# A change to a kernel

A Trainium2 kernel in Tile. Each change is traced through the code before it is run; then its result is given, and at the end why.

## The inputs

From the reference program:

~~~python
D_MODEL = 1024
BATCH = 1
SEQ = 256
DEPTH = 2
N_BRANCH = 4
HEAD_DIM = 64
BRANCH_WIDTH = D_MODEL // N_BRANCH
N_HEADS = BRANCH_WIDTH // HEAD_DIM
NORM_EPS = 1e-6
RW_DECAY_LORA = 64
RW_AAA_LORA = 64
RW_GATE_LORA = 128
RW_DECAY_SCALE = 0.606531
RW_LN_EPS = 64e-5
SB_BLOCK = 128
RET_CHUNK = 128
RET_GN_EPS = 1e-5
ROPE_BASE = 10000.0
CONV_WIDTH = 31
CONV_LN_EPS = 1e-5
D_FF = 2816
N_EXPERTS = 8
TOP_K = 2
D_FF_EXPERT = 1408
MOE_BLOCK = 256
RW_IN = 3 * BRANCH_WIDTH + RW_DECAY_LORA + RW_AAA_LORA + RW_GATE_LORA
SB_IN = 3 * BRANCH_WIDTH
RET_IN = 4 * BRANCH_WIDTH
CONV_IN = 2 * BRANCH_WIDTH
N_IN = RW_IN + SB_IN + RET_IN + CONV_IN
MIX_SPLITS = [RW_IN, RW_IN + SB_IN, RW_IN + SB_IN + RET_IN]
RW_SPLITS = [BRANCH_WIDTH, 2 * BRANCH_WIDTH, 3 * BRANCH_WIDTH,
             3 * BRANCH_WIDTH + RW_DECAY_LORA, 3 * BRANCH_WIDTH + RW_DECAY_LORA + RW_AAA_LORA]
DEPTH_2 = 1
N_HEADS_2 = 8
N_KV_GROUPS = 2
GROUP_SIZE = N_HEADS_2 // N_KV_GROUPS
CMP_STRIDE = 16
def setup_inputs(seed=0):
    out = dict(first_inputs(seed))
    for name, value in second_inputs(seed + 1).items():
        if name != "x":
            out[name + "_2"] = value
    return out
def setup_inputs(seed=0):
    import zlib
    import numpy as np
    out = dict(_drawn_inputs(seed))
    spreads = {}
    factors = {'rw_w2': 3.013,
     'rw_k_k': 15.136,
     'rw_ln_b': 8.0,
     'sb_q_norm': 3.072,
     'sb_k_norm': 2.737,
     'conv_b': 7.087,
     'conv_ln_b': 8.0,
     'q_norm_gain_2': 8.0,
     'k_norm_gain_2': 8.0,
     'cmp_b1_2': 8.0,
     'lru_ba_2': 64.0,
     'lru_bx_2': 45.236,
     'rel_bias_2': 5.845}
    for name, (base, spread) in spreads.items():
        noise = np.random.default_rng([zlib.crc32(name.encode()), seed]).standard_normal(out[name].shape)
        drawn = base * np.exp(spread * noise) if base else spread * noise
        out[name] = __import__('jax').numpy.asarray(drawn.astype(out[name].dtype))
    for name, factor in factors.items():
        out[name] = (out[name] * factor).astype(out[name].dtype)
    return out
~~~

## The kernel

This version passes the check below. Parts that the changes do not touch are left out, as marked.

~~~python
import math
from contextlib import ExitStack
import numpy as np
import concourse.bass as bass
import concourse.tile as tile
from concourse import mybir
F32 = mybir.dt.float32
F32R = mybir.dt.float32r
I32 = mybir.dt.int32
AF = mybir.ActivationFunctionType
OP = mybir.AluOpType
AX = mybir.AxisListType
PSUM = bass.MemoryType.PSUM
DRAM = bass.MemoryType.DRAM
P = 128
T = 256
LL = (0, 512)
BEHIND = ((386, 47), (390, 56), (406, 164), (416, 177), (670, 277), (676, 302), (684, 311), (688, 366), (700, 411))
BEHIND_2 = ((124, 139), (170, 192), (180, 241), (186, 288), (248, 476), (260, 530))
D = 1024
KC = 8
NEG = -1e30
_C = {}
def _constants():
    s = np.arange(P)[:, None]
    t = np.arange(P)[None, :]
    f = np.float32
    same = (s // 64) == (t // 64)
    lt = (s < t).astype(f)
    d = np.arange(P) % 64
    tt = np.arange(T)
    mix = {}
    mix["reset"] = np.broadcast_to((tt % 64 != 0).astype(f), (P, T))
    mix["mq"] = (same & (s <= t)).astype(f)
    mix["mk"] = (same & (s < t)).astype(f)
    mix["l1t"] = ((s // 2 == t // 2) & (t % 2 == 1) & (s % 2 == 0)).astype(f)
    for m in (2, 4, 8, 16, 32):
        mix[f"lv{m}"] = ((s // (2 * m) == t // (2 * m)) & ((s // m) % 2 == 1) & ((t // m) % 2 == 0)).astype(f)
    mix["id64"] = (np.arange(P)[:, None] % 64 == np.arange(64)[None, :]).astype(f)
    mix["ntri"] = np.where(s >= t, -1.0, 0.0).astype(f)
    mix["lt"] = lt
    mix["neg"] = np.where(s < t, 0.0, NEG).astype(f)
    perm = np.zeros((P, P), f)
    perm[np.arange(P), (np.arange(P) // 64) * 64 + (d + 32) % 64] = 1.0
    mix["perm"] = perm
    inv = (10000.0 ** (-np.arange(0, 64, 2, dtype=np.float64) / 64)).astype(f)
    ang = (tt[None, :].astype(f) * inv[d % 32][:, None]).astype(np.float64)
    mix["cos"] = np.cos(ang).astype(f)
    mix["sin"] = (np.sin(ang) * np.where(d < 32, -1.0, 1.0)[:, None]).astype(f)
    mix["le"] = (s <= t).astype(f)
    lg = np.log(1.0 - 2.0 ** (-5.0 - np.arange(4)))
    pos = np.arange(2)[None, :, None] * P + np.arange(P)[:, None, None]
    mix["gs"] = (np.exp(-pos * lg) * 0.125).reshape(P, 8)
    mix["gt"] = np.exp(pos * lg).reshape(P, 8)
# ... lines 55 to 68 stand in the diff
            o += v.shape[1]
        res[g] = np.ascontiguousarray(np.concatenate([np.asarray(v, f) for v in blocks.values()], axis=1))
    dist = 255 - np.arange(384)
    n = np.maximum(dist, 0)
    nf = np.maximum(n, 1).astype(f)
    large = 16 + (np.log(nf / f(16)) / f(math.log(128 / 16)) * f(16)).astype(np.int32)
    large = np.minimum(large, 31)
    bucket = np.where(n < 16, n, large)
    line = np.zeros((33, 384), f)
# ... lines 78 to 85 left out
def build(tc, I, out, dbg=None, upto=99):
    nc = tc.nc
    V, S, G = nc.vector, nc.scalar, nc.gpsimd
    dma = nc.sync.dma_start
    es = ExitStack()
    nosync = mybir.DependencyInfo(mybir.DependencyClass.NoSync, mybir.DependencyReason.DATA)
    def dump(name, ap):
        if dbg is not None and name in dbg:
            nc.gpsimd.dma_start(out=dbg[name], in_=ap)
    cp = es.enter_context(tc.tile_pool(name="cp", bufs=1))
    wp = es.enter_context(tc.tile_pool(name="wp", bufs=4))
    pp = es.enter_context(tc.tile_pool(name="pp", bufs=4, space=PSUM))
    dp = es.enter_context(tc.tile_pool(name="dp", bufs=1, space=DRAM))
    rec = [None]
    class Recorded:
        def __getattr__(self, name):
            def call(*a, **k):
                i = getattr(nc.tensor, name)(*a, **k)
                if rec[0] is not None:
                    rec[0].append(i)
                return i
            return call
    TE = Recorded()
    def behind_fill(chain, fill, places):
        for c, f in places:
# ... lines 111 to 116 stand in the diff
        if chain:
            k = id(b)
            if k in last_in and last_in[k][0] is b:
                tc.add_manual_dep(i.ins, last_in[k][1].ins.name, nosync, reason="bank order")
            last_in[k] = (b, i)
        return i
    ap_ = es.enter_context(tc.tile_pool(name="acts", bufs=1))
    ctile = {}
    late = {}
    def cload(g, pool, eng):
        ctile[g] = pool.tile(list(_CONST[g].shape), F32, name=g)
        eng.dma_start(out=ctile[g], in_=I[g])
    def C(k):
        g, o, n = _C[k]
        return ctile[g][:, o:o + n]
# ... lines 132 to 137 left out
    def loaded_rows(pool, items, name, eng, hold=lambda i: i):
        n = sum(r for _, _, r in items)
        rows = pool.tile([P, P], F32, name=name + "r", tag=name + "r", bufs=1)
        if n < P:
            hold(V.memset(rows, 0.0))
        o, where = 0, {}
        for key, src, r in items:
            where[key] = (o, r)
            if src.shape[-1] == 64:
                for hf in range(2):
                    eng.dma_start(out=rows[o:o + r, hf * 64:hf * 64 + 64], in_=src)
            else:
                eng.dma_start(out=rows[o:o + r, :], in_=src)
            o += r
        return rows, n, where, name
    def turned_columns(loaded, hold=lambda i: i):
        rows, n, where, name = loaded
# ... lines 155 to 157 left out
        hold(V.tensor_copy(out=cols[:, 0], in_=ps[:, :n]))
# ... lines 159 to 165 left out
        S.copy(out=hi, in_=src)
        V.tensor_sub(out=lo, in0=src, in1=hi)
    def wsplit(raw, k, n, perm=False):
        with tc.high_priority(offset=HP[0]):
            return wsplit_(raw, k, n, perm)
    HP = [0, 0]
    more = {"pool": None, "raw": 0, "split": 0, "few": 0, "lead": 0}
    turn = {"raw": 0, "split": 0}
    lead = {"n": 0, "ops": (), "hold": (), "late": None}
    behind = []
    def slot(kind, shapes):
# ... lines 177 to 180 left out
        at = min(more["lead"], own)
        if t_ < at or t_ >= at + 3:
            t_ -= 3 * (t_ >= at)
            return [more["pool"].tile(sh, dt, name=nm, tag=f"{nm}x{t_}", bufs=1) for nm, sh, dt in shapes]
        return [wp.tile(sh, dt, name=nm, tag=nm, bufs=3) for nm, sh, dt in shapes]
    def spare(pool, raw, split_, lead=0):
        more.update(pool=pool, raw=raw, split=split_, few=0, lead=lead)
        turn.update(raw=0, split=0)
    def wsplit_(raw, k, n, perm):
# ... lines 190 to 200 left out
        else:
            a = S.copy(out=h, in_=raw)
            i = V.tensor_sub(out=o, in0=raw, in1=h)
            if lead["n"]:
                lead["n"] -= 1
                if lead["late"] and not lead["n"]:
                    tc.add_manual_dep(i.ins, lead["late"].ins.name, nosync, reason="choice first")
                for x, y in zip((a, i), lead["ops"]):
                    tc.add_manual_dep(x.ins, y.ins.name, nosync, reason="activations first")
                for r in lead["hold"]:
                    tc.add_manual_dep(r.ins, i.ins.name, nosync, reason="first half first")
                lead["hold"] = ()
            if behind:
                tc.add_manual_dep(i.ins, behind.pop().ins.name, nosync, reason="norm first")
        return h, o
    def wload(src, k, n, rows=False, pinned=False):
        with tc.high_priority(offset=HP[1]):
            return wload_(src, k, n, rows, pinned)
    def wload_(src, k, n, rows, pinned):
# ... lines 220 to 227 left out
        elif rows:
# ... lines 229 to 235 left out
    def wstream(W, c0, cn, K, perm=False, rows=False, raw=None, pre=None):
        if raw is not None:
# ... lines 238 to 241 left out
        for k0 in range(0, K, per):
            kn = min(per, K - k0)
            rs = slice(k0 * P, (k0 + kn) * P)
            src = [W[rs, a:a + w] for a, w in c0] if isinstance(c0, list) else W[rs, c0:c0 + cn]
            raw = pre.pop(0) if pre else wload(src, kn, cn, rows)
# ... lines 247 to 249 left out
                h, o = wsplit(raw[:, k1:k1 + ks], ks, cn, perm)
                yield k0 + k1, ks, h, o
    def dense(W, c0, cn, K, act, jobs, perm=False, rows=False, raw=None, pre=None):
        kth = lambda a, kc: a[kc // 2][:, kc % 2] if isinstance(a, list) else a[:, kc]
        res, regions = [], []
        cur, used = None, 512
# ... lines 256 to 262 stand in the diff
                used += T
            else:
# ... lines 265 to 271 stand in the diff
                    used += n
                res.append((cur, aps))
        first = {}
        for k0, ks, h, o in wstream(W, c0, cn, K, perm, rows, raw, pre):
            for kk in range(ks):
                kc = k0 + kk
                ah, al = kth(act[0], kc), kth(act[1], kc)
                for b, isfirst, kind, off, n, ap, j in regions:
                    if kind == "T":
                        ps = ((h[:, kk, off:off + n], ah), (h[:, kk, off:off + n], al), (o[:, kk, off:off + n], ah))
                    else:
                        x0, x1 = ah[:, j * P:(j + 1) * P], al[:, j * P:(j + 1) * P]
                        ps = ((x0, h[:, kk, off:off + n]), (x0, o[:, kk, off:off + n]), (x1, h[:, kk, off:off + n]))
                    for q, (a, m) in enumerate(ps):
                        st = kc == 0 and q == 0
                        i = TE.matmul(ap, a, m, start=st and isfirst, stop=kc == K - 1 and q == 2, skip_group_check=True)
                        if st:
                            if isfirst:
                                first[id(b)] = i
                            else:
                                tc.add_manual_dep(i.ins, first[id(b)].ins.name, nosync, reason="bank order")
        return [r[1] for r in res], [r[0] for r in res]
    def inv_sqrt(pool, sums, n, mul, add, nm):
        st = pool.tile([P, 2, n], F32, name=nm, tag=nm, bufs=2)
        if mul is None:
# ... lines 297 to 299 left out
        G.tensor_tensor(out=st[:, 1], in0=st[:, 0], in1=mhalf.to_broadcast([P, n]), op=OP.pow)
        return st[:, 1]
    def tok_scale(pool, sq, ns, mul, add, nm):
        b_ = bank()
        for q, x in enumerate(sq):
            for j in range(2):
                mm(b_, b_[:, j:j + 1], x[:, j * P:(j + 1) * P], ones[:, 0:1], start=q == 0 and j == 0, stop=q == ns - 1, chain=q == 0)
# ... lines 307 to 310 left out
        V.tensor_copy(out=rb, in_=r.unsqueeze(2).to_broadcast([P, 2, P]))
        b_ = bank()
# ... lines 313 to 316 left out
        b_ = bank()
# ... lines 318 to 328 left out
        V.tensor_copy(out=rb[:w, :nt].rearrange("p a h d -> p (a h) d"), in_=r[:w].unsqueeze(2).to_broadcast([w, 2 * nt, 64]))
        b_ = bank()
# ... lines 331 to 333 left out
    def norm(gain, pool, tag, bufs, room=(), ahead=400, halves=False):
        early = [], []
        sums = None
        for q in range(4):
# ... lines 338 to 344 left out
            with tc.high_priority(offset=ahead):
                sq = room[q] if room else pool.tile([P, 2, T], F32, name="nsq", tag=tag, bufs=bufs)
# ... lines 347 to 350 left out
            if halves and q == 1:
                for r in late["residuals"][2:]:
                    tc.add_manual_dep(r.ins, i2.ins.name, nosync, reason="first half first")
# ... lines 354 to 356 left out
        with tc.high_priority(offset=ahead):
            rs = tok_scale(ap_, [sums[:, 0], sums[:, 1]], 2, 1.0 / D, 1e-6, "nrm")
            rsb = ap_.tile([P, T], F32, name="nrsb", tag="nrsb")
            S.copy(out=rsb, in_=rs)
        def finish():
            for q in range(4):
                hf = room[q] if room else pool.tile([P, 2, T], F32, name="nhf", tag=tag, bufs=bufs)
                for c in range(2):
                    k = 2 * q + c
                    V.scalar_tensor_tensor(hf[:, c], xT[:, k], gain[:, k:k + 1], rsb, op0=OP.mult, op1=OP.mult)
                split(hf, hh[:, 2 * q:2 * q + 2], hl[:, 2 * q:2 * q + 2])
        late.update(early=early, rsb=rsb[:, None, :].to_broadcast([P, 2, T]), finish=finish)
        return hh, hl
    def ln_rows(mp, y, eps_v, nm):
        st = mp.tile([P, 4, 8], F32, name=nm + "st")
        V.tensor_reduce(out=st[:, 0], in_=y, axis=AX.X, op=OP.add)
        V.tensor_scalar(st[:, 0], st[:, 0], -1.0 / 64, None, op0=OP.mult)
        V.tensor_tensor(out=y, in0=y, in1=st[:, 0].unsqueeze(2).to_broadcast([P, 8, 64]), op=OP.add)
        sq = mp.tile([P, 8, 64], F32, name=nm + "sq", tag="lnsq")
        S.activation(out=sq, in_=y, func=AF.Square)
        V.tensor_reduce(out=st[:, 1], in_=sq, axis=AX.X, op=OP.add)
        r = inv_sqrt(mp, st[:, 1], 8, 1.0 / 64, eps_v, nm + "is")
        V.tensor_tensor(out=y, in0=y, in1=r.unsqueeze(2).to_broadcast([P, 8, 64]), op=OP.mult)
    def bc_rows(mp, src, n, nm):
        t_ = mp.tile([P, n], F32, name=nm)
        nc.gpsimd.dma_start(out=t_, in_=bass.AP(tensor=src.tensor, offset=src.offset, ap=[[0, P], [1, n]]))
        return t_
    fl = lambda a: a.rearrange("p a b -> p (a b)")
    TJ = [("T", 128 * c, 128) for c in range(4)]
    def run(g):
        for _ in g:
            pass
    def alternate(*gens):
        gens = list(gens)
        while gens:
            for g in list(gens):
                try:
                    next(g)
                except StopIteration:
                    gens.remove(g)
    def mix_layer(l):
        with ExitStack() as ls_:
            mg = ls_.enter_context(tc.tile_pool(name=f"mg{l}", bufs=1, reuse_waits="tile"))
            mp = ls_.enter_context(tc.tile_pool(name=f"mix{l}", bufs=1, reuse_waits="tile"))
# ... lines 401 to 406 stand in the diff
            cload("c_mix", mp, nc.sync if l == 0 else nc.gpsimd)
            wa = mp.tile([P, 256], F32, name="wa")
            nc.gpsimd.dma_start(out=wa[0:64], in_=I["rw_w2"][l])
            nc.gpsimd.dma_start(out=wa[64:128], in_=I["rw_a2"][l])
            g2 = mp.tile([P, 256], F32, name="g2")
# ... lines 412 to 417 left out
            for g in (1, 0):
                early = l == 1 and g == 1
                aps, bk = dense(W, g * 512, 512, KC, late["early"] if early else hact, TJ, pre=start["pre"][g] if l == 0 else None)
# ... lines 421 to 430 left out
                for c in range(4):
                    b = 4 * g + c
                    pt = pts[b // 2]
                    S.activation(out=pt[:, b % 2], in_=aps[c], func=AF.Copy, scale=omu[:, b:b + 1])
# ... lines 435 to 442 left out
            for b in range(2):
                S.activation(out=ls[:, b], in_=bw[:, b * T:(b + 1) * T], func=AF.Tanh, scale=0.5, bias=pc("w0", 1)[:, b:b + 1])
# ... lines 445 to 492 left out
            def solve(j):
# ... lines 494 to 515 left out
                for m in (2, 4, 8, 16, 32):
# ... lines 517 to 521 left out
                    r_ = t4("r_")
# ... lines 523 to 541 left out
                for c in range(2):
                    t0 = c * 64
                    b_ = bank()
                    for h in range(4):
                        b, r0 = h // 2, (h % 2) * 64
                        hs = slice(h * 64, (h + 1) * 64)
                        mm(b_, b_[r0:r0 + 64, b * 64:(b + 1) * 64], mu_[t0:t0 + 64, h, 0:64], br[t0:t0 + 64, j, hs], chain=True)
                    for b in range(2):
                        for lhs, rhs, s0 in ((br, mu_, True), (kr, vr, False)):
                            for par in range(2):
                                h, r0 = 2 * b + par, par * 64
                                hs = slice(h * 64, (h + 1) * 64)
# ... lines 554 to 637 left out
            def stick_in():
                _, bk = dense(W, 1024, 512, KC, hact, TJ)
# ... lines 640 to 642 left out
                _, bk = dense(W, 1536, 256, KC, hact, [("R", 0, 256)])
                S.copy(out=fl(svr), in_=bk[0])
            def conv_in():
                _, bk = dense(W, 2816, 512, KC, hact, TJ)
# ... lines 647 to 651 left out
            def retention_in():
                _, bk = dense(W, 1792, 512, KC, hact, TJ)
# ... lines 654 to 667 left out
            def big():
                return mg.tile([P, 512], F32, name="gth", tag="gth", bufs=13)
            def stick():
                gq = mp.tile([P, 1], F32, name="gq")
                V.tensor_scalar(gq, pc("sq"), 0.125, None, op0=OP.mult)
                for src, g_, tg in ((sq_, gq, "kk"), (sk_, pc("sk"), "bt")):
                    sq = tmp([P, 2, T], "ssq", tg)
# ... lines 675 to 694 left out
                with tc.high_priority(offset=1000):
                    for tm in sps:
                        lns.append(S.activation(out=tm, in_=tm, func=AF.Ln, bias=1.0))
                        tc.add_manual_dep(lns[-1].ins, e.ins.name, nosync, reason="one table")
                obs = []
                for hp in range(2):
                    for h in (2 * hp, 2 * hp + 1):
# ... lines 702 to 709 left out
                        tc.add_manual_dep(e.ins, lns[-1].ins.name, nosync, reason="one table")
# ... lines 711 to 726 left out
            def retention():
# ... lines 728 to 737 left out
                V.tensor_tensor(out=vv, in0=vv, in1=C("gs").unsqueeze(2).to_broadcast([P, 8, 64]), op=OP.mult)
                o = big().rearrange("p (a b) -> p a b", b=64)
                for hp in range(2):
# ... lines 741 to 751 left out
                    for par in range(2):
                        h, sc = 2 * hp + par, scs[par]
                        hs = slice(h * 64, (h + 1) * 64)
# ... lines 755 to 809 left out
            def gates(i):
                ths = []
                for g in range(2):
                    _, gb = dense(I["w_gate"][l, i], g * 512, 512, KC, hact, TJ)
                    for c in range(2):
                        th = mg.tile([P, 512], F32, name="gth", tag="gth", bufs=13)
                        S.activation(out=th, in_=gb[2 * c], func=AF.Tanh, scale=0.5)
                        ths.append(th)
                return ths
            def outputs(i, ths=None, merged=None):
                raw = wload(I["w_branch"][l, i], 2, 1024)
                res = []
                for g in range(2):
                    _, bb = dense(None, 0, 512, 2, branch[i], TJ, raw=raw[:, :, g * 512:(g + 1) * 512])
                    for c in range(2):
                        if ths is None:
                            res.append(mg.tile([P, 512], F32, name="gth", tag="gth", bufs=13))
# ... lines 827 to 830 left out
                        if merged is not None:
# ... lines 832 to 836 left out
            rec[0] = None
            behind_fill(chain, filler, BEHIND)
# ... lines 839 to 844 left out
            for g in range(2):
                _, gb = dense(I["w_gate"][l, 0], g * 512, 512, KC, hact, TJ)
                if g:
                    HP[0], HP[1] = 0, 0
                for c in range(2):
                    q = 2 * g + c
                    th = mg.tile([P, 512], F32, name="gth", tag="gth", bufs=13)
                    S.activation(out=th, in_=gb[2 * c], func=AF.Tanh, scale=0.5)
                    V.scalar_tensor_tensor(th, th, 1.0, raw0[q], op0=OP.add, op1=OP.mult)
# ... lines 854 to 863 stand in the diff
        late["residuals"] = (late.get("residuals", []) + [i])[-4:]
    def late_loads(pool):
        rows = loaded_rows(pool, [("cw", I["conv_w_2"].rearrange("k (a b) -> (k a) b", b=P), 16)]
                      + [(k, I[nm].rearrange("(a b) -> a b", b=P), 4) for k, nm in
                         (("cb", "conv_b_2"), ("ba", "lru_ba_2"), ("bx", "lru_bx_2"), ("lam", "lru_lambda_2"))]
                      + [("qn", I["q_norm_gain_2"].rearrange("(a b) -> a b", a=1), 1), ("kn", I["k_norm_gain_2"], 3),
# ... lines 870 to 876 left out
        return rows, rb, lin
    def late_constants(pool, loaded):
        rows, rb, lin = loaded
        pc2 = turned_columns(rows, pin)
        spl = cp.tile([P, 4], F32, name="spl")
        l1 = pool.tile([P, 4, 4], F32, name="l1")
        S.activation(out=l1[:, 0], in_=pc2("lam"), func=AF.Abs)
        S.activation(out=l1[:, 0], in_=l1[:, 0], func=AF.Exp, scale=-1.0)
        V.tensor_scalar(l1[:, 1], l1[:, 0], 2.0, None, op0=OP.add)
        V.reciprocal(out=l1[:, 1], in_=l1[:, 1])
        V.tensor_tensor(out=l1[:, 0], in0=l1[:, 0], in1=l1[:, 1], op=OP.mult)
        V.tensor_tensor(out=l1[:, 1], in0=l1[:, 0], in1=l1[:, 0], op=OP.mult)
# ... lines 889 to 892 left out
        V.tensor_tensor(out=l1[:, 2], in0=l1[:, 2], in1=l1[:, 0], op=OP.mult)
# ... lines 894 to 896 left out
        pin(V.tensor_copy(out=rbb, in_=rb.unsqueeze(2).to_broadcast([33, 8, P])))
        lines = dp.tile([P, 8, 384], F32, name="lines")
        late.update(pc2=pc2, spl=spl, lines=lines)
# ... lines 900 to 916 left out
    def nsa_qkv(np_, W, hact):
# ... lines 918 to 924 left out
        V.tensor_tensor(out=ck, in0=bk[0].rearrange("p (a b) -> p a b", b=T), in1=late["rsb"], op=OP.mult)
        V.tensor_tensor(out=k2[:, 0], in0=a2, in1=late["rsb"][:, 0], op=OP.mult)
# ... lines 927 to 929 left out
        (a0, a1), _ = dense(W, [(1024, 256), (1792, 24)], 280, KC, late["early"], [("T", 0, 128), ("R", 128, 152)])
        late["finish"]()
        V.tensor_tensor(out=k2[:, 1], in0=a0, in1=late["rsb"][:, 0], op=OP.mult)
# ... lines 933 to 938 left out
        V.tensor_scalar(brg, brg, 0.25, 0.25, op0=OP.mult, op1=OP.add)
        _, bk = dense(W, 0, 512, KC, hact, tj, perm=True)
# ... lines 941 to 943 left out
    def silu_gate(np_, W, c0, hact, name, perm):
        fl = lambda a: a.rearrange("p a b -> p (a b)")
        _, bk = dense(W, c0, 512, KC, hact, TJ, perm=perm)
# ... lines 947 to 952 left out
    def head_norm(np_, src, n, gains, mul):
        sq = np_.tile([P, 512], F32, name="hnsq", tag="hnsq", bufs=2)
        S.activation(out=sq[:, :n], in_=src, func=AF.Square)
# ... lines 956 to 958 left out
    def nsa(np_, q, k2, vs, ck, brg, bias, ncw2):
# ... lines 960 to 1024 left out
        for j in range(2):
            js = slice(j * P, (j + 1) * P)
            n = 7 if j == 0 else 15
            off = (P if j == 0 else 0) + 31
# ... lines 1029 to 1058 left out
            off = 0 if j else P
            pts = []
            for s_ in range(2):
                K_ = nk * P
                per = 512 // K_
                pt_ = np_.tile([P, 2, 8, P], F32, name="npt", tag=f"npt{s_}")
# ... lines 1065 to 1131 left out
        V.scalar_tensor_tensor(ri, ri, 1.0, uc, op0=OP.add, op1=OP.mult)
        a2 = np_.tile([P, 4, T], F32, name="la2", tag="lu")
        S.activation(out=a2, in_=ra, func=AF.Exp, scale=2.0)
        tn = np_.tile([P, 4, T], F32, name="ltn", tag="lbd")
        S.activation(out=tn, in_=ra, func=AF.Tanh, scale=-1.0)
        S.activation(out=ra, in_=ra, func=AF.Exp)
        V.scalar_tensor_tensor(tn, a2, 1.0, tn, op0=OP.add, op1=OP.mult)
        S.activation(out=tn, in_=tn, func=AF.Sqrt, scale=0.0625)
        V.tensor_tensor(out=ri, in0=ri, in1=tn, op=OP.mult)
# ... lines 1141 to 1144 left out
    def second():
        W = I["w_in_2"]
        with ExitStack() as ss_:
            gp = ss_.enter_context(tc.tile_pool(name="sg2", bufs=1, reuse_waits="tile"))
            np_ = ss_.enter_context(tc.tile_pool(name="nsa", bufs=1, reuse_waits="tile"))
# ... lines 1150 to 1165 left out
            box = {}
            def keep(k, g):
                box[k] = yield from g
            lg = keep("b", lru(np_, W, hact))
# ... lines 1170 to 1178 left out
            yb = box["b"]
# ... lines 1180 to 1189 left out
            for key, goff in (("b", 3864), ("a", 2840)):
                gate[key] = []
                for g in range(2):
                    _, gb = dense(W, goff + g * 512, 512, KC, hact, TJ)
# ... lines 1194 to 1198 left out
            behind_fill(chain, filler, BEHIND_2)
            mh = ap_.tile([P, KC, T], F32R, name="mh2", tag="acth", bufs=1)
            ml = ap_.tile([P, KC, T], F32R, name="ml2", tag="actl", bufs=1)
            for key, wname, act in (("b", "w_proj_b_2", (ybh, ybl)), ("a", "w_proj_a_2", (yah, yal))):
                for g in range(2):
                    _, bb = dense(I[wname], g * 512, 512, 4, act, TJ, rows=(key == "a"))
# ... lines 1205 to 1213 left out
            for j in range(2):
                for hf in range(2):
                    b_ = bank()
                    for c in range(4):
                        TE.transpose(b_[:, c * P:(c + 1) * P], xT[:, hf * 4 + c, j * P:(j + 1) * P], ident)
                    S.copy(out=xr[:, j, hf * 512:(hf + 1) * 512], in_=b_)
            ov = out[0].rearrange("(j p) d -> p j d", p=P)
            for g in range(2):
                (a0,), _ = dense(I["w_out_2"], g * 512, 512, KC, (mh, ml), [("R", 0, 512)])
# ... lines 1223 to 1226 left out
    def moe(gain):
        with ExitStack() as fs:
            fp = fs.enter_context(tc.tile_pool(name="moe", bufs=1, reuse_waits="tile"))
            own = 6, 2
            spare(fp, *own, 3)
            FE = 1408
            w13 = I["moe_w1"][0], I["moe_w3"][0]
            pre = [], []
            for n in range(own[0] + 2):
# ... lines 1236 to 1268 stand in the diff
                S.copy(out=part, in_=lg[:, :T])
                b_ = bank("mm")
                for j in range(2):
                    mm(b_, b_[:, j * 16:(j + 1) * 16], part[:, j * P:(j + 1) * P], C("mfold"))
                lv = b_[:, :32].rearrange("p (j c) -> p j c", c=16)
                L0, L1 = lv[:, :, 0:8], fp.tile([P, 2, 8], F32, name="L1")
                bc8 = lambda a: a.unsqueeze(2).to_broadcast([P, 2, 8])
                hot = fp.tile([P, 2, 2, 8], F32, name="hot")
                mx = fp.tile([P, 2, 2], F32, name="mx")
                t1 = fp.tile([P, 2, 8], F32, name="t1")
                ix = fp.tile([P, 2], F32, name="ix")
                for q, L in enumerate((L0, L1)):
                    V.tensor_reduce(out=mx[:, q], in_=L, axis=AX.X, op=OP.max)
                    V.tensor_tensor(out=t1, in0=L, in1=bc8(mx[:, q]), op=OP.is_equal)
                    V.tensor_tensor(out=t1, in0=t1, in1=io8, op=OP.mult)
                    V.tensor_reduce(out=ix, in_=t1, axis=AX.X, op=OP.min)
                    V.tensor_tensor(out=hot[:, q], in0=io8, in1=bc8(ix), op=OP.is_equal)
                    if q == 0:
                        V.scalar_tensor_tensor(L1, hot[:, q], -3e38, L0, op0=OP.mult, op1=OP.add)
                        rs = inv_sqrt(fp, lv[:, :, 8], 2, 1.0 / D, 1e-6, "mrs")
                msk = fp.tile([P, 2, 8], F32, name="msk")
                picked = V.tensor_tensor(out=msk, in0=hot[:, 0], in1=hot[:, 1], op=OP.add)
                b_ = bank("mm")
                m16 = msk.rearrange("p a b -> p (a b)")
                mm(b_, b_[:, 0:16], C("mlt"), m16, stop=False, chain=True)
                mm(b_, b_[:, 8:16], ones, msk[:, 0], start=False, chain=True)
                mm(b_, b_[:, 16:32], ones, m16, start=False, chain=True)
                pos = fp.tile([P, 2, 8], F32, name="pos")
# ... lines 1297 to 1316 stand in the diff
                V.tensor_scalar(ix, g12[:, 1], 1.0, None, op0=OP.add)
                V.reciprocal(out=g12[:, 0], in_=ix)
                V.tensor_tensor(out=g12[:, 1], in0=g12[:, 1], in1=g12[:, 0], op=OP.mult)
                V.tensor_tensor(out=gate, in0=hot[:, 0], in1=bc8(g12[:, 0]), op=OP.mult)
                V.tensor_tensor(out=t1, in0=hot[:, 1], in1=bc8(g12[:, 1]), op=OP.mult)
                V.tensor_tensor(out=gate, in0=gate, in1=t1, op=OP.add)
                V.tensor_scalar(gate, gate, 0.5, None, op0=OP.mult)
            def gather(e0, off, box, both=False):
                Q = fp.tile([P, 2, 2, P], F32R, name="Q", tag="Q")
                at = pos[:, :, e0:e0 + 2]
                if off:
                    pe_ = fp.tile([P, 2, 2], F32, name="pe_", tag="pe_", bufs=2)
                    V.tensor_scalar(pe_, at, float(-off), None, op0=OP.add)
                    at = pe_
                late["Q"] = V.tensor_tensor(out=Q, in0=C("iota")[:, None, None, :].to_broadcast([P, 2, 2, P]), in1=at.unsqueeze(3).to_broadcast([P, 2, 2, P]), op=OP.is_equal)
                pieces = [(q, x) for q in range(4) for x in range(2)]
                for q, x in sorted(pieces, key=lambda p: p[1]) if both else pieces:
                    b_ = bank()
                    for c in range(2):
                        kc = q * 2 + c
                        for j in range(2):
                            mm(b_, b_[:, c * T:(c + 1) * T], hr[x][:, j, kc * P:(kc + 1) * P], Q[:, j].rearrange("p a b -> p (a b)"), start=j == 0, stop=j == 1, chain=True)
                    dst = xg[:, x, 2 * q:2 * q + 2].rearrange("p k e t -> p (k e t)")
                    if both and x:
                        V.tensor_copy(out=dst, in_=b_)
                    else:
                        S.copy(out=dst, in_=b_)
                    yield
                Qf = Q.bitcast(F32)
                b_ = bank()
# ... lines 1347 to 1364 stand in the diff
                turned = []
                def turn_(c0, cn, th):
                    b_ = bank()
                    nb = cn // P
                    for c in range(nb):
                        TE.transpose(b_[:, c * P:(c + 1) * P], th[:, c * P:(c + 1) * P], ident)
                    f0 = c0 // P
                    split(b_[:, :cn].rearrange("p (a b) -> p a b", b=P), uh[:, f0:f0 + nb], ul[:, f0:f0 + nb])
                for c0 in range(0, FE, 512):
                    cn = min(512, FE - c0)
                    ((a_,),), _ = dense(w13[0][e], c0, cn, KC, xge, [("S", 0, cn)], pre=pre[0])
                    th = fp.tile([P, 512], F32, name="mth", tag="mth", bufs=3)
                    S.activation(out=th[:, :cn], in_=a_, func=AF.Tanh, scale=0.5)
                    V.scalar_tensor_tensor(th[:, :cn], th[:, :cn], 1.0, a_, op0=OP.add, op1=OP.mult)
                    if c0 == 0 and between:
                        between()
                    if turned:
                        turn_(*turned.pop())
# ... lines 1383 to 1389 stand in the diff
                    for kk in range(ks):
                        kc = k0 + kk
                        for hf in range(2):
                            cs = slice(hf * 512, (hf + 1) * 512)
                            for q, (x_, m_) in enumerate(((uh[:, kc], h[:, kk, cs]), (uh[:, kc], o[:, kk, cs]), (ul[:, kc], h[:, kk, cs]))):
# ... lines 1395 to 1400 stand in the diff
                    S.activation(out=y[:, 0, hs], in_=yb[hf], func=AF.Copy, scale=gs)
                    V.scalar_tensor_tensor(y[:, 1, hs], yb[hf], gs, y[:, 0, hs], op0=OP.mult, op1=OP.subtract)
                return y
            def scatter(parts):
                if not parts:
                    return
                for q in range(4):
                    b_ = bank()
                    for c in range(2):
                        cs = slice((2 * q + c) * P, (2 * q + c + 1) * P)
                        ps = [(y[:, x, cs], pt_) for y, pt_ in parts for x in range(2)]
                        for n, (y_, pt_) in enumerate(ps):
# ... lines 1413 to 1421 stand in the diff
                ready, steps = [], None
                if i == 0 or e == 7:
                    ready, pending = pending, []
# ... lines 1425 to 1448 stand in the diff
    ones = cp.tile([P, P], F32, name="ones")
    V.memset(ones, 1.0)
    smallc = cp.tile([P, 8], F32, name="smallc")
    V.memset(smallc, -0.5)
    mhalf = smallc[:, 0:1]
    xT = cp.tile([P, KC, T], F32, name="xT")
    start = {}
    def rows_turned(src, q):
        ps = bank()
        for c in range(2):
            for j in range(2):
                k = (2 * q + c) * P
                TE.transpose(ps[:, c * T + j * P:c * T + (j + 1) * P], src[j][k // 512][:, k % 512:k % 512 + P], ident)
        return ps
    def first_norm(mg, mp):
        half = lambda: [[mg.tile([P, 512], F32, name="gth", tag="gth", bufs=13) for _ in range(2)] for _ in range(2)]
        x_rows, h_rows = half(), half()
# ... lines 1466 to 1468 left out
        grows = loaded_rows(mp, [("nm", r128(I["norm_mix"]), 16), ("nf", r128(I["norm_ffn"]), 16),
                                 ("ng", I["norm_gain_2"].rearrange("(a b) -> a b", b=P), 8)], "pcg", nc.scalar)
        start["pre"] = {1: [wload(I["w_in"][0, k * P:(k + 4) * P, 512:1024], 4, 512) for k in (0, 4)],
# ... lines 1472 to 1476 left out
        V.tensor_tensor(out=xs[:, 0], in0=xs[:, 0], in1=xs[:, 1], op=OP.add)
        rs = inv_sqrt(mp, xs[:, 0], 2, 1.0 / D, 1e-6, "xis")
        for a in range(2):
            for j in range(2):
                i = V.tensor_scalar(h_rows[j][a], x_rows[j][a], rs[:, j:j + 1], None, op0=OP.mult)
        behind.append(i)
        start["gains"] = turned_columns(grows)
        hh, hl = ap_.tile([P, KC, T], F32R, name="hh", tag="acth", bufs=1), ap_.tile([P, KC, T], F32R, name="hl", tag="actl", bufs=1)
# ... lines 1485 to 1502 left out
    gains = lambda *a: start["gains"](*a)
    for l in range(2):
# ... lines 1505 to 1509 left out
        if l == 0:
            with ExitStack() as fs:
                fp = fs.enter_context(tc.tile_pool(name="ffn", bufs=2, reuse_waits="tile"))
# ... lines 1513 to 1515 left out
                first = {}
                F = 2816
                def down(f0, uh, ul):
                    for k0, ks, h, o in wstream(I["ffn_w2"][0][f0 * P:(f0 + 2) * P], 0, 1024, 2):
                        for kk in range(ks):
                            kc = f0 + k0 + kk
                            a0, a1 = uh[:, k0 + kk], ul[:, k0 + kk]
                            for b in range(KC):
                                acc = accs[b // 2][:, (b % 2) * T:(b % 2 + 1) * T]
                                cs = slice(b * P, (b + 1) * P)
                                for q, (x_, m_) in enumerate(((h[:, kk, cs], a0), (h[:, kk, cs], a1), (o[:, kk, cs], a0))):
# ... lines 1527 to 1530 left out
                                    elif st:
                                        tc.add_manual_dep(i.ins, first[b // 2].ins.name, nosync, reason="bank order")
                ready = []
                for g0 in range(0, F, 512):
                    cn = min(512, F - g0)
                    jobs = [("T", 128 * c, 128) for c in range(cn // P)]
                    _, ba = dense(I["ffn_w1"][0], g0, cn, KC, hact if g0 else late["early"], jobs)
# ... lines 1538 to 1551 left out
                    ready = []
                    _, bb = dense(I["ffn_w3"][0], g0, cn, KC, hact, jobs)
# ... lines 1554 to 1603 left out
~~~

## The check

Each version is built for the chip and then run in the instruction-level simulator with its race detector on. The run must end, and the outputs must be finite and agree with the reference within bounds. A version can fail by a data race, a semaphore race, a deadlock, NaN or inf, wrong values, a read of memory that it has not written, or a refusal by the build. The simulator fills memory that was never written with NaN and refuses most reads of bytes that still belong to an earlier tile. Tile gives a tile its slot at its first write; tiles of one tag take their slots in the order in which the code first writes them, while other ready work may be reordered; a deadlock over slots is found when the kernel is built.

## Change 1, to the kernel above

~~~diff
--- before.py
+++ after.py
@@ -55,14 +55,15 @@
     ident = {"ident": (s == t), "bones": same}
     moe = {"mlt": lt, "iota": np.broadcast_to(np.arange(P, dtype=f), (P, P)),
            "io8": np.broadcast_to(np.tile(np.arange(8, dtype=f) - 8.0, 2), (P, 16)),
-           "mfold": np.arange(P)[:, None] % 32 == np.arange(16)[None, :], "col8": np.broadcast_to(np.arange(32) == 8, (P, 32))}
+           "mfold": np.arange(P)[:, None] % 32 == np.arange(16)[None, :]}
+    col = {"col8": np.broadcast_to(np.arange(32) == 8, (P, 32))}
     cm = np.zeros((P, 2, 16))
     for j in range(2):
         for c in range(15):
             cm[:, j, c] = (128 * j + np.arange(P) - (16 * c + 31)) >= 0
     nsa = {"cmask": cm.reshape(P, 32), "fold": np.arange(P)[:, None] % 32 == np.arange(32)[None, :]}
     res = {}
-    for g, blocks in (("c_id", ident), ("c_mix", mix), ("c_moe", moe), ("c_nsa", nsa)):
+    for g, blocks in (("c_id", ident), ("c_mix", mix), ("c_moe", moe), ("c_col", col), ("c_nsa", nsa)):
         o = 0
         for k, v in blocks.items():
             _C[k] = (g, o, v.shape[1])
@@ -111,6 +112,7 @@
             tc.add_manual_dep(chain[c].ins, fill[f].ins.name, nosync, reason="filled")
     def bank(tag="mx"):
         return pp.tile([P, 512], F32, name=tag, tag=tag, bufs=4)
+    into = ["mm"]
     last_in = {}
     def mm(b, ap, lhsT, rhs, start=True, stop=True, chain=False):
         i = TE.matmul(ap, lhsT, rhs, start=start, stop=stop, skip_group_check=True)
@@ -256,7 +258,7 @@
         for kind, off, n in jobs:
             if kind == "T":
                 if used + T > 512:
-                    cur, used = bank("mm"), 0
+                    cur, used = bank(into[0]), 0
                 ap = cur[:n, used:used + T]
                 regions.append((cur, used == 0, kind, off, n, ap, 0))
                 res.append((cur, ap))
@@ -265,7 +267,7 @@
                 aps = []
                 for j in range(2 if kind == "R" else 1):
                     if used + n > 512 or n == 512:
-                        cur, used = bank("mm"), 0
+                        cur, used = bank(into[0]), 0
                     ap = cur[:, used:used + n]
                     regions.append((cur, used == 0, kind, off, n, ap, j))
                     aps.append(ap)
@@ -401,6 +403,8 @@
             W = I["w_in"][l]
             pc = lambda k, half=0: start["pcd" if k == "dw" else "pcv"](k, l, 2, half)
             branch = {}
+            if l == 1:
+                router(mp)
             tmp = lambda shape, nm, tag: mp.tile(shape, F32, name=nm, tag=tag)
             t2 = lambda nm, tag=None: mp.tile([P, 2, T], F32, name=nm, tag=tag or nm)
             hact = first_norm(mg, mp) if l == 0 else norm(gains("nm", l, 2), mg, "gth", 13)
@@ -854,10 +858,41 @@
                     V.tensor_tensor(out=th, in0=merged[q], in1=th, op=OP.add)
                     split(th.rearrange("p (a b) -> p a b", b=T), mh[q], ml[q])
             for g in range(2):
+                rec[0] = filler = []
                 _, bb = dense(I["w_out"][l], g * 512, 512, KC, (mh, ml), TJ)
+                if g and l == 1:
+                    rec[0] = chain = []
+                    late["routed"] = r_ = {"lg": bank("mm"), "rows": [[bank()] for _ in range(2)]}
+                    half = [mg.tile([P, 512], F32, name="gth", tag="gth", bufs=13) for _ in range(4)]
+                    routed(r_, 0, [x.rearrange("p (a b) -> p a b", b=T) for x in half])
+                    for i in chain:
+                        tc.add_manual_dep(filler[60].ins, i.ins.name, nosync, reason="first half first")
+                rec[0] = None
                 for c in range(2):
                     residual(bb[2 * c], 4 * g + 2 * c)
             dump(f"xm{l}", xT)
+    def router(pool):
+        late["rt"] = rt = pool.tile([P, KC, 32], F32, name="rt")
+        G.memset(rt, 0.0)
+        nc.gpsimd.dma_start(out=rt[:, :, 0:8], in_=I["router"][0].rearrange("(k p) e -> p k e", p=P))
+        cload("c_col", pool, nc.gpsimd)
+    def routed(r_, hf, tiles):
+        lg, rows, rt = r_["lg"], r_["rows"], late["rt"]
+        gain = gains("nf", 1, 2)
+        hT, sq = tiles[:2], tiles[2:]
+        for q in range(2):
+            for c in range(2):
+                k = 4 * hf + 2 * q + c
+                S.activation(out=hT[q][:, c], in_=xT[:, k], func=AF.Copy, scale=gain[:, k:k + 1])
+            V.tensor_tensor(out=sq[q], in0=xT[:, 4 * hf + 2 * q:4 * hf + 2 * q + 2], in1=xT[:, 4 * hf + 2 * q:4 * hf + 2 * q + 2], op=OP.mult)
+            for c in range(2):
+                k = 4 * hf + 2 * q + c
+                for r, lhs, rhs in ((k % 4, rt[:, k], hT[q][:, c]), ((k + 2) % 4, C("col8"), sq[q][:, c])):
+                    mm(lg, lg[r * 32:r * 32 + 32, :T], lhs, rhs, start=k < 2, stop=k > 5, chain=True)
+        for q in range(2):
+            for c in range(2):
+                for j in range(2):
+                    TE.transpose(rows[j][hf][:, (2 * q + c) * P:(2 * q + c + 1) * P], hT[q][:, c, j * P:(j + 1) * P], ident)
     def residual(aps_banks, c2):
         xv = fl(xT[:, c2:c2 + 2])
         i = V.scalar_tensor_tensor(xv, aps_banks, 0.5, xv, op0=OP.mult, op1=OP.add)
@@ -1236,33 +1271,15 @@
                 c0, x, k = n // 4 * 512, n // 2 % 2, n % 2 * 4
                 pre[x].append(wload(w13[x][0, k * P:(k + 4) * P, c0:c0 + 512], 4, 512, pinned=True))
             xg = fp.tile([P, 2, KC, 2, P], F32R, name="xg")
-            hT = fp.tile([P, KC, T], F32, name="hT", tag="y", bufs=2)
+            hT = fp.tile([P, 4, T], F32, name="hT", tag="y", bufs=2)
             cload("c_moe", fp, nc.gpsimd)
-            rt = fp.tile([P, KC, 32], F32, name="rt")
-            G.memset(rt, 0.0)
-            nc.gpsimd.dma_start(out=rt[:, :, 0:8], in_=I["router"][0].rearrange("(k p) e -> p k e", p=P))
-            msq = [fp.tile([P, 2, T], F32, name="msq", tag="mth", bufs=3) for _ in range(3)]
+            router(fp)
             mu = fp.tile([P, 2, 11, P], F32R, name="mu")
             hr = [ap_.tile([P, 2, D], F32R, name=f"hr{x}", tag=t_, bufs=1) for x, t_ in enumerate(("acth", "actl"))]
-            lg = bank("mm")
-            rows = [[bank() for _ in range(2)] for _ in range(2)]
-            for q in range(4):
-                for c in range(2):
-                    k = 2 * q + c
-                    S.activation(out=hT[:, k], in_=xT[:, k], func=AF.Copy, scale=gain[:, k:k + 1])
-                sq = msq.pop() if msq else fp.tile([P, 2, T], F32, name="msq", tag="mth", bufs=3)
-                i = V.tensor_tensor(out=sq, in0=xT[:, 2 * q:2 * q + 2], in1=xT[:, 2 * q:2 * q + 2], op=OP.mult)
-                if q == 1:
-                    for r in late["residuals"][2:]:
-                        tc.add_manual_dep(r.ins, i.ins.name, nosync, reason="first half first")
-                for c in range(2):
-                    k = 2 * q + c
-                    for r, lhs, rhs in ((k % 4, rt[:, k], hT[:, k]), ((k + 2) % 4, C("col8"), sq[:, c])):
-                        mm(lg, lg[r * 32:r * 32 + 32, :T], lhs, rhs, start=k < 2, stop=k > 5, chain=True)
-                for c in range(2):
-                    k = 2 * q + c
-                    for j in range(2):
-                        TE.transpose(rows[j][k // 4][:, k % 4 * P:(k % 4 + 1) * P], hT[:, k, j * P:(j + 1) * P], ident)
+            lg, rows = late["routed"]["lg"], late["routed"]["rows"]
+            for x in rows:
+                x.append(bank())
+            routed(late["routed"], 1, [hT[:, 2 * q:2 * q + 2] for q in range(2)] + [fp.tile([P, 2, T], F32, name="msq", tag="mth", bufs=3) for _ in range(2)])
             io8 = C("io8").rearrange("p (a b) -> p a b", b=8)
             with tc.high_priority(offset=400):
                 part = fp.tile([P, T], F32, name="part")
@@ -1297,20 +1314,22 @@
                 V.scalar_tensor_tensor(pos, b_[:, 0:16].rearrange("p (a b) -> p a b", b=8), 1.0, msk, op0=OP.add, op1=OP.mult)
                 V.tensor_scalar(pos, pos, 1.0, None, op0=OP.subtract)
                 cnt = fp.tile([P, 2, 8], F32, name="cnt")
-                V.tensor_copy(out=cnt, in_=b_[:, 16:32].rearrange("p (a b) -> p a b", b=8))
-                V.tensor_tensor(out=cnt[:, 0], in0=cnt[:, 0], in1=cnt[:, 1], op=OP.add)
-                V.tensor_reduce(out=cnt[:, 1, 0:1], in_=cnt[:, 0], axis=AX.X, op=OP.max)
                 cnti = fp.tile([P, 1], I32, name="cnti")
-                V.tensor_copy(out=cnti, in_=cnt[:, 1, 0:1])
-                for j in range(2):
-                    for hf in range(2):
-                        hs = slice(hf * 512, (hf + 1) * 512)
+                counted = b_
+                lows = []
+                for hf in range(2):
+                    hs = slice(hf * 512, (hf + 1) * 512)
+                    for j in range(2):
                         S.activation(out=hr[0][:, j, hs], in_=rows[j][hf], func=AF.Copy, scale=rs[:, j:j + 1])
-                        i = V.scalar_tensor_tensor(hr[1][:, j, hs], rows[j][hf], rs[:, j:j + 1], hr[0][:, j, hs], op0=OP.mult, op1=OP.subtract)
-                        tc.add_manual_dep(i.ins, picked.ins.name, nosync, reason="choice first")
+                        lows.append(V.scalar_tensor_tensor(hr[1][:, j, hs], rows[j][hf], rs[:, j:j + 1], hr[0][:, j, hs], op0=OP.mult, op1=OP.subtract))
+                        tc.add_manual_dep(lows[-1].ins, picked.ins.name, nosync, reason="choice first")
             g12 = fp.tile([P, 2, 2], F32, name="g12")
             gate = fp.tile([P, 2, 8], F32, name="gate")
             def gates():
+                V.tensor_copy(out=cnt, in_=counted[:, 16:32].rearrange("p (a b) -> p a b", b=8))
+                V.tensor_tensor(out=cnt[:, 0], in0=cnt[:, 0], in1=cnt[:, 1], op=OP.add)
+                V.tensor_reduce(out=cnt[:, 1, 0:1], in_=cnt[:, 0], axis=AX.X, op=OP.max)
+                V.tensor_copy(out=cnti, in_=cnt[:, 1, 0:1])
                 V.tensor_sub(out=g12[:, 1], in0=mx[:, 1], in1=mx[:, 0])
                 V.tensor_tensor(out=g12[:, 1], in0=g12[:, 1], in1=rs, op=OP.mult)
                 S.activation(out=g12[:, 1], in_=g12[:, 1], func=AF.Exp)
@@ -1347,18 +1366,18 @@
                 for e in range(2):
                     for j in range(2):
                         TE.transpose(b_[:, e * T + j * P:e * T + (j + 1) * P], Qf[:, j, e], ident)
-                pt_ = fp.tile([P, 2, T], F32R, name="pt_", tag="pt_", bufs=2)
+                pt_ = fp.tile([P, 2, T], F32R, name="pt_", tag=f"pt_{off}", bufs=1 if off else 2)
                 S.copy(out=pt_.rearrange("p a b -> p (a b)"), in_=b_)
                 yield
                 b_ = bank()
                 for e in range(2):
                     for j in range(2):
                         mm(b_, b_[:, e:e + 1], Qf[:, j, e], gate[:, j, e0 + e:e0 + e + 1], start=j == 0, stop=j == 1, chain=True)
-                gs = fp.tile([P, 2], F32, name="gs", tag="gs", bufs=2)
+                gs = fp.tile([P, 2], F32, name="gs", tag=f"gs{off}", bufs=2)
                 V.tensor_copy(out=gs, in_=b_[:, 0:2])
                 box[:] = pt_, gs
                 yield
-            def ffn(e, gs, pre=(None, None), between=None, steps=None):
+            def ffn(e, gs, pre=(None, None), between=None, steps=None, other=None):
                 w2 = I["moe_w2"][0, e]
                 xge = xg[:, 0, :, e % 2], xg[:, 1, :, e % 2]
                 uh, ul = mu[:, 0], mu[:, 1]
@@ -1383,7 +1402,7 @@
                     ((c_,),), _ = dense(w13[1][e], c0, cn, KC, xge, [("S", 0, cn)], pre=pre[1])
                     V.tensor_tensor(out=th[:, :cn], in0=th[:, :cn], in1=c_, op=OP.mult)
                     turned.append((c0, cn, th))
-                yb = [bank(), bank()]
+                yb = [bank("mm" if other else "mx") for _ in range(2)]
                 for k0, ks, h, o in wstream(w2, 0, 1024, 11):
                     if k0 == 2:
                         turn_(*turned.pop())
@@ -1395,6 +1414,8 @@
                                 mm(None, yb[hf], x_, m_, start=kc == 0 and q == 0, stop=kc == 10 and q == 2)
                         if steps:
                             next(steps, None)
+                if other:
+                    other()
                 y = fp.tile([P, 2, D], F32R, name="y", tag="y", bufs=2)
                 for hf in range(2):
                     hs = slice(hf * 512, (hf + 1) * 512)
@@ -1413,9 +1434,30 @@
                             mm(b_, b_[:, c * T:(c + 1) * T], y_, pt_, start=n == 0, stop=n == len(ps) - 1, chain=True)
                     xv = xT[:, 2 * q:2 * q + 2].rearrange("p a b -> p (a b)")
                     V.tensor_tensor(out=xv, in0=b_, in1=xv, op=OP.add)
+            def beyond():
+                held = dict(more), dict(turn)
+                more["few"] = 1
+                with tc.If(full > P):
+                    into[0] = "mx"
+                    for e in range(8):
+                        if e % 2 == 0:
+                            box = []
+                            run(gather(e, P, box))
+                        y = ffn(e, box[1][:, e % 2:e % 2 + 1])
+                        scatter([(y, box[0][:, e % 2])])
+                into[0] = "mm"
+                more.update(held[0])
+                turn.update(held[1])
             now, nxt, pending = [], [], []
+            with tc.high_priority(offset=400):
+                first = gather(0, 0, now, True)
+                next(first)
+                for r in lows[1:]:
+                    tc.add_manual_dep(r.ins, late["Q"].ins.name, nosync, reason="slots first")
+                for _ in range(7):
+                    next(first)
             gates()
-            run(gather(0, 0, now, True))
+            run(first)
             lead.update(n=2, ops=(), hold=(), late=late["Q"])
             for e in range(8):
                 i = e % 2
@@ -1425,24 +1467,14 @@
                 if i and e < 7:
                     nxt = []
                     steps = gather(e + 1, 0, nxt)
-                y = ffn(e, now[1][:, i:i + 1], pre, lambda a=ready: scatter(a), steps)
+                if e == 7:
+                    full = nc.values_load(cnti[0:1, 0:1], min_val=0, max_val=T)
+                y = ffn(e, now[1][:, i:i + 1], pre, lambda a=ready: scatter(a), steps, beyond if e == 7 else None)
                 pending.append((y, now[0][:, i]))
                 if steps:
                     run(steps)
                     now = nxt
             scatter(pending)
-            full = nc.values_load(cnti[0:1, 0:1], min_val=0, max_val=T)
-            held = dict(more), dict(turn)
-            more["few"] = 1
-            with tc.If(full > P, preferred_fallthrough_block=False):
-                for e in range(8):
-                    if e % 2 == 0:
-                        box = []
-                        run(gather(e, P, box))
-                    y = ffn(e, box[1][:, e % 2:e % 2 + 1])
-                    scatter([(y, box[0][:, e % 2])])
-            more.update(held[0])
-            turn.update(held[1])
             spare(None, 0, 0)
     cload("c_id", cp, nc.sync)
     ident, bones = C("ident"), C("bones")
~~~

### Trace

1. Hunks in order.
- Constants: `col8` leaves `c_moe` for a new group `c_col` [128,32].
- `into = ["mm"]`; `dense` takes `bank(into[0])`.
- `mix_layer`, l==1: `router(mp)`; after the second `w_out` dense it takes `lg` ("mm") and two "mx" banks, four "gth" tiles, runs `routed(r_, 0)` and adds deps from `filler[60]` onto the chain.
- New `router` (rt, c_col) and `routed` (hT, sq, lg matmuls, transposes into `rows[j][hf]`).
- `moe`: hT halves to [P,4,T], `router(fp)` again, two more "mx" banks, `routed(.., 1)`.
- The cnt ops move into `gates()`; the hr loop order is swapped; `counted = b_` ("mm").
- `pt_` and `gs` tags depend on `off`; `ffn` gains `other`, and yb takes "mm" when it is set.
- The `If` moves into `beyond`, called inside `ffn(7)`; the first gather is split around `gates()`.

2. Constants. `_C["col8"]` is ("c_col",0,32) and `mfold` keeps its offset. `cload` reads `_CONST[g]` and `I[g]`; their construction is left out, and `res` is filled per group by the printed loop. `router` runs before each `C("col8")` use: mp's copy serves hf=0, fp's copy serves hf=1. `late["rt"]` is replaced before `routed(..,1)` reads it, so the closed pool mp is never read afterwards.

3. Does `routed(r_,0)` read updated xT? It reads k=0..3. `residual(bb[0],0)` and `residual(bb[2],2)` of g=0 are traced earlier and write xT[:,0:4]. The g=1 residuals write 4..7 before `moe` reads them. Both halves see the post-residual values.

4. lg accumulation, as (weight region k%4, col8 region (k+2)%4):
- k=0: regions 0 and 2, start. k=1: regions 1 and 3, start.
- k=2: 2 and 0. k=3: 3 and 1.
- k=4,5 accumulate; k=6,7 stop.
The Trainium skill, PSUM page, gives the zero region as bank × written quadrants, so each start clears only its own 32 partitions. `chain=True` keys on the same `lg` object in both halves, so the order carries over. Intervening matmuls use other banks, since lg stays live in pool `pp`.

5. "mm" slots at g=1, bufs=4. `dense` with TJ uses two banks (T=256, two jobs each): bb0 and bb2. With lg that makes 3. The g=0 banks are freed by their residuals, which the chain needs anyway. filler[0..59] first-write bb0 and bb2 (indices 0 and 6 of the 12 matmuls per kc), then lg follows, in code order. filler[60] is kc=5, first matmul, of 96. The chain depends on the g=0 residuals, rt, c_col and gth slots, and none of these needs filler[60] or later. No cycle arises on TensorE.

6. "gth" slots, bufs=13. At `w_out` the earlier gth tiles have been consumed into mh/ml, which dense reads from kc=0. With K=8, kc=6,7 use mh[3], whose split needs only gate work traced earlier. Four slots free without any dependence on filler[60].

7. "mx" slots. rows[0][0] and rows[1][0] are held from the mixer, and rows[·][1] are added in moe: 4 of 4, as in the old code. No `bank()` is traced between them in the printed lines; lines 1505–1509 are left out, and step 1's `gains("nf",1,2)` only looks up columns. With the new order, hf=0,j=0 frees rows[0][0] after hr[0] and lows[0]. The gather's `Q` needs pos, `C("iota")` and the "Q" tag, so `lows[1:]` waiting on `Q` closes no loop. The first gather bank waits on rows[0][0], released by lows[0], which is exempt from that dep. lows[1:] then run once Q is issued.

8. `counted` ("mm") stays live until `gates()`. gates depends on mx, rs and counted, not on any "mm" allocation. Live "mm" tiles there are lg (freed by `part`), the mfold bank and counted. `gates()` is traced before the `gs` matmuls because `first` has advanced only 8 yields (the xg pieces); the 9th yield is pt_ and the 10th reads `gate`. `cnti` is written before `values_load`.

9. `ffn(7)` and the `If`. yb takes two "mm" banks and accumulates before the If; its readers come after it. `between` for e=7 scatters `pending`, so earlier y tiles are read before the block. `steps` is None for e=7. Live across the If: yb (2 "mm"), `now`'s pt_0 and gs0, xT. Inside:
- `into[0]="mx"`, so dense uses "mx".
- Inner `ffn` has other=None, so its yb is "mx".
- Tags `pt_128` (bufs 1) and `gs128` leave pt_0 and gs0 untouched.
- xg and mu are overwritten, but expert 7's reads of both (w1/w3 dense, w2 matmuls) are traced earlier and nothing after the If reads them.

10. Are four "mx" slots enough inside? For c0=0: a_ is read by Tanh and the scalar_tensor_tensor, then freed; c_ is freed by the multiply. `turn_` takes one bank and frees it after `split`. In the w2 stage yb holds 2 and `turn_` at k0==2 takes a third. yb is first written at k0=0, before that bank, matching code order. Scatter takes one at a time after yb is read. The peak is 3 or 4, with no bank waiting on a later one.

11. `pt_128` with bufs=1. gather(e=2) writes the new pt_ after scatter(e=1), the last reader of the old one, which is traced before it. The "y" tag (bufs=2) inside is used serially. The outer `y` of e=7 is first written after the block, and no outer y is live across it.

12. Block ordering. The If is scheduled as a unit. The w2 matmuls of expert 7 precede it, and their weight slots are released by those matmuls. If the branch is taken, the block's matmuls and transposes write only "mx" banks, so the finished yb data persists. The scatters add into xT, and additions reordered around expert 7's scatter change rounding only. `more` and `turn` are restored after the block. `full` is bound before `beyond` is called.

13. Operands. The `cnt` copy is VectorE reading one PSUM input. `G.memset` targets SBUF. The rt and c_col loads are fp32 to fp32 on GpSimd. sq has both SBUF inputs at partition 0.

14. Space. mp gains 1024+128 bytes per partition. In fp, `pt_128` adds 2·256·4=2048, `gs128` a few padded bytes, and c_col offsets what c_moe lost. Tag y stays sized by y at 8192 bytes. The totals cannot be formed because the allocation lines are left out.

15. Weighing. No printed line gives a race, an unwritten read or a slot cycle. The riskiest new access is yb of expert 7 held in PSUM across the If, read afterwards; `into[0] = "mx"` together with `bank("mm" if other else "mx")` keeps the block off those banks. The remaining exposure is the extra 2 KiB in the moe pool and the 1.1 KiB in the mixer pool, then slot scheduling around the block. The forecast is a pass.

Verdict before the run: it passes the check (chance of passing: 66 in 100).

### Result

The version passed the check.

## Why change 1 passed

A near version deadlocked:

~~~text
DeadlockException: Deadlock detected!
Tile wh_8785 (needed by I-8787, InstTensorCopy from kernel.py::205) is waiting for a slot of tag 'wh' (without tag= or offset=, a tile's tag is its name) of pool 'wp' (bufs=3); all of that tag's slots are held by wh_8699, wh_8727, wh_8757.
If the tiles on a line above must be live at the same time, raise bufs= for their tag or give some of them another tag.
  line 1633, in kernel: with tile.TileContext(nc) as tc:
~~~

From that version to this one:

~~~diff
--- before.py
+++ after.py
@@ -18,5 +18,4 @@
 BEHIND = ((386, 47), (390, 56), (406, 164), (416, 177), (670, 277), (676, 302), (684, 311), (688, 366), (700, 411))
 BEHIND_2 = ((124, 139), (170, 192), (180, 241), (186, 288), (248, 476), (260, 530))
-BEHIND_1 = ((0, 40),)
 D = 1024
 KC = 8
@@ -860,4 +859,6 @@
                     split(th.rearrange("p (a b) -> p a b", b=T), mh[q], ml[q])
             for g in range(2):
+                rec[0] = filler = []
+                _, bb = dense(I["w_out"][l], g * 512, 512, KC, (mh, ml), TJ)
                 if g and l == 1:
                     rec[0] = chain = []
@@ -865,9 +866,7 @@
                     half = [mg.tile([P, 512], F32, name="gth", tag="gth", bufs=13) for _ in range(4)]
                     routed(r_, 0, [x.rearrange("p (a b) -> p a b", b=T) for x in half])
-                    rec[0] = filler = []
-                _, bb = dense(I["w_out"][l], g * 512, 512, KC, (mh, ml), TJ)
-                if rec[0] is not None:
-                    rec[0] = None
-                    behind_fill(chain, filler, BEHIND_1)
+                    for i in chain:
+                        tc.add_manual_dep(filler[60].ins, i.ins.name, nosync, reason="first half first")
+                rec[0] = None
                 for c in range(2):
                     residual(bb[2 * c], 4 * g + 2 * c)
~~~

The weakest place is the interleaving of `routed(r_, 0, ...)` with the second `w_out` `dense`. Both take "mm" banks. The deciding rule comes from the check's description of Tile, not from a skill page: tiles of one tag are first written in code order.

In the near version `routed` is traced before `dense`, so `lg`, first written by `chain[0]`, must precede both `dense` banks, first written by `filler[0]` and `filler[6]`. `BEHIND_1 = ((0, 40),)` makes `chain[0]` wait for `filler[40]` (40 = 3·12 + 4, so kc=3), which accumulates into the bank that `filler[0]` opens. That is a cycle.

The message names no "mm" tile, only wh_8785 waiting on tag 'wh' (bufs=3), held by wh_8699, wh_8727 and wh_8757. These are likely split weight tiles of the stalled `dense`: no matmul runs to release them, so the fourth finds no slot.

Here `dense` is traced before `bank("mm")` for `lg`, and the edge is reversed: `tc.add_manual_dep(filler[60].ins, i.ins.name, ...)` holds `filler[60]` (kc=5) behind the 16 chain instructions. Both `dense` banks are opened before `lg`, `lg` takes a slot freed by a g=0 `residual`, and no chain instruction needs `filler[60]`. The chip was not run.

The trace in hindsight. Step 5 decided it: `filler[0]` and `filler[6]` open the `dense` banks before `lg`, and the chain needs nothing from `filler[60]` on. Step 15 ranked `yb` across the `If` as riskiest, while the near run failed at the interleaving of step 5.

Steps 2, 6, 7, 10 and 12 rested partly on left-out lines: `_CONST` and `I[g]`, the release of "gth" tiles, `gains`, the `wstream` piece size and weight slots. The result settles the doubts of steps 14 and 15: the 2048 extra bytes for `pt_128` and the 1152 in `mp` fit, and the slots around the `If` schedule without deadlock.

To carry over. When a change interleaves two matmul streams with `add_manual_dep` and both allocate from one pool tag, check that no tile's first write waits on an instruction that needs a tile of that tag written later in code order. A deadlock message may name a tag that is only stalled downstream of such a cycle.
